# A change to a kernel

A Trainium2 kernel in raw Bass. Each change is traced through the code before it is run; then its result is given, and at the end why.

## The inputs

From the reference program:

~~~python
D_MODEL = 1024
BATCH = 1
SEQ = 256
DEPTH = 1
PLE_DIM = 256
GMLP_WIDTH = 1024
GMLP_GROUPS = 8
GMLP_CHUNK = 128
MOBA_HEADS = 8
MOBA_HEAD_DIM = 128
MOBA_WIDTH = MOBA_HEADS * MOBA_HEAD_DIM
MOBA_BLOCK = 256
MOBA_TOPK = 3
MOBA_QCHUNK = 32
REL_BUCKETS = 32
REL_MAX_DISTANCE = 1024
PEER_HEADS = 8
PEER_N_KEYS = 128
PEER_N_EXPERTS = PEER_N_KEYS * PEER_N_KEYS
PEER_TOPK = 16
PEER_KEY_DIM = 256
PEER_KEY_HALF = PEER_KEY_DIM // 2
PEER_TOK_CHUNK = 128
IN_WIDTHS = (GMLP_WIDTH, GMLP_WIDTH, MOBA_WIDTH, MOBA_WIDTH, MOBA_WIDTH, D_MODEL, D_MODEL)
IN_TOTAL = sum(IN_WIDTHS)
LN_EPS = 1e-5
NEG_INF = -1e30
_first_inputs = first_inputs
_narrow_inputs = first_inputs
DEPTH_2 = 2
N_MIXERS = 3
HEAD_DIM = 64
N_HEADS = D_MODEL // HEAD_DIM
D_FF = 4 * D_MODEL
ROPE_THETA = 10000.0
NORM_EPS = 1e-6
NEG_INF_2 = -1e30
NSA_KV_GROUPS = 4
NSA_CMP_LEN = 32
NSA_CMP_STRIDE = 16
NSA_CMP_HIDDEN = 4 * HEAD_DIM
NSA_SEL_LEN = 64
NSA_TOP_N = 16
NSA_WINDOW = 512
NSA_SEL_QBLOCK = 32
def setup_inputs(seed=0):
    out = dict(first_inputs(seed))
    for name, value in second_inputs(seed + 1).items():
        if name != "x":
            out[name + "_2"] = value
    for name, value in third_inputs(seed + 2).items():
        if name != "x":
            out[name + "_3"] = value
    return out
def setup_inputs(seed=0):
    import zlib
    import numpy as np
    out = dict(_drawn_inputs(seed))
    spreads = {}
    factors = {'norm_g_2': 8.0,
     'nsa_cmp_pos_2': 6.475,
     'fox_b_f_2': 3.433,
     'c_3': 3.462,
     'ada_w_3': 3.309,
     'ada_b_3': 8.0,
     'norm1_w_3': 8.0,
     'norm2_w_3': 8.0,
     'final_norm_w_3': 7.536,
     'm_w_in_3': 7.485,
     'm_i_bias_3': 24.396,
     'm_f_bias_3': 8.0,
     'm_conv_w_3': 8.0,
     'm_conv_b_3': 64.0,
     'm_norm_w_3': 8.0,
     'm_w_out_3': 7.55,
     'h_w_in_3': 6.355,
     'h_norm_w_3': 64.0,
     'h_w_out_3': 6.298,
     'ffn_w_gate_3': 6.019,
     'ffn_w_up_3': 5.619,
     'ffn_w_down_3': 5.657,
     'moe_router_3': 8.0,
     'moe_w_gate_3': 8.0,
     'moe_w_up_3': 7.524,
     'moe_w_down_3': 7.494}
    for name, (base, spread) in spreads.items():
        noise = np.random.default_rng([zlib.crc32(name.encode()), seed]).standard_normal(out[name].shape)
        drawn = base * np.exp(spread * noise) if base else spread * noise
        out[name] = jnp.asarray(drawn.astype(out[name].dtype))
    for name, factor in factors.items():
        out[name] = (out[name] * factor).astype(out[name].dtype)
    return out
~~~

## The kernel

This version passes the check below. Parts that the changes do not touch are left out, as marked.

~~~python
import math
from contextlib import ExitStack, contextmanager
import concourse.bass as bass
import numpy as np
from concourse import mybir
F32 = mybir.dt.float32
F32R = mybir.dt.float32r
BF16 = mybir.dt.bfloat16
U32 = mybir.dt.uint32
ALU = mybir.AluOpType
ACT = mybir.ActivationFunctionType
AX = mybir.AxisListType
P = 128
TOKENS = 256
# ... lines 15 to 25 left out
HEADS_A, HEADS_B, HEADS_C = 8, 16, 8
KEYS, TOPK, PEER_HEADS = 128, 16, 8
GROUPS, REP, HD = 4, 4, 64
# ... lines 29 to 32 left out
PLAIN = 3
# ... lines 34 to 43 left out
LOG_FLOOR = math.log(1e-30)
# ... lines 45 to 68 left out
    def product(w, step=WIDE):
# ... lines 70 to 185 left out
class Chain:
    def __init__(self, eng, sem):
        self.eng, self.sem, self.n = eng, sem, 0
    def __call__(self, ins):
        self.n += 1
        ins.then_inc(self.sem, 1)
        self.eng.wait_ge(self.sem, self.n)
# ... lines 193 to 233 left out
class Parts:
# ... lines 235 to 237 left out
        self.high_ready, self.split, self.block_used = high_ready, split, block_used
# ... lines 239 to 248 left out
    def high(self, act, end):
        for b in range(self.n_high, min(end, len(self.blocks))):
            if self.blocks[b][2] == 0:
                self.stream.wait(act, self.blocks[b][0])
            if b >= self.SLOTS:
                act.wait_ge(self.block_used, b - self.SLOTS + 1)
            act.activation(self.place(self.hi, b), self.raw(b), ACT.Copy).then_inc(self.high_ready, 1)
            self.n_high = b + 1
    def low(self, dve, end):
        for b in range(self.n_low, min(end, len(self.blocks))):
            dve.wait_ge(self.high_ready, b + 1)
            dve.tensor_tensor(self.place(self.lo, b), self.raw(b), self.place(self.hi, b), ALU.subtract).then_inc(self.split, 1)
            self.n_low = b + 1
# ... lines 262 to 279 left out
def build(nc, d, widths, offsets):
    ctx = ExitStack()
    with ctx:
# ... lines 283 to 286 left out
        def sbuf(name, shape, dt=F32, mem=ctx):
            return mem.enter_context(buffer(name, shape, dt))
# ... lines 289 to 291 left out
        def signals(*names):
            stage[0] += 1
            sems = [nc.alloc_semaphore(f"{n}_{stage[0]}") for n in names]
            if former:
                nc.clear_and_free_semaphores(former)
            former[:] = sems
            yield sems
        ring = sbuf("ring", [P, RING, CHUNK])
        x = sbuf("x", [P, TT, D])
        hT = sbuf("hT", [P, DK, TOKENS])
# ... lines 302 to 304 left out
        ones = sbuf("ones", [P, TOKENS])
# ... lines 306 to 354 left out
        PARTS = ("high_ready", "split", "block_used")
# ... lines 356 to 364 left out
        def parts_t(pe, weights, x_parts, at, ready, freed, x_ready=None):
# ... lines 366 to 382 left out
        def parts_n(pe, weights, x_parts, at, ready, freed, x_ready=None):
# ... lines 384 to 419 left out
        spare = sbuf("spare", [P, TT])
# ... lines 421 to 472 left out
        class PreNorm:
            SIGNALS = ("x_var_ready", "x_rstd_ready", "x_scaled", "x_turned", "x_turned_read", "x_act_hi",
# ... lines 475 to 480 left out
            def scale(self, dve):
                for t in range(TT):
                    variance(dve, x_squares, t, x_square_parts[0]).then_inc(self.var_ready, 1)
                for t in range(TT):
                    dve.wait_ge(self.rstd_ready, t + 1)
                    dve.tensor_scalar(self.xhat[:, t, :], x[:, t, :], rstd[:, t:t + 1], None, ALU.mult).then_inc(self.scaled, 1)
# ... lines 487 to 500 left out
            def split(self, dve):
                for b in range(DK):
                    dve.wait_ge(self.turned_read, b + 1)
                    if b % 2:
                        split_block(dve, hT, self.parts, b, self.part_hi, self.ready, b // 2)
                    else:
                        dve.wait_ge(self.act_hi, b // 2 + 1)
                        dve.tensor_tensor(self.parts[1][:, b, :], hT[:, b, :], self.parts[0][:, b, :],
                                          ALU.subtract).then_inc(self.ready, 1)
# ... lines 510 to 535 left out
        def mixers(mem):
            x_parts = token_parts(mem)
            uT, qT, kT = (sbuf(n, [P, DK, TOKENS], mem=mem) for n in ("uT", "qT", "kT"))
# ... lines 539 to 636 left out
            scale = float(P) ** -0.5
# ... lines 638 to 758 left out
        class HeadsT:
            SIGNALS = ("o_high_ready", "o_ready")
# ... lines 761 to 766 left out
            def high(self, act):
                for b in range(4):
                    act.activation(self.parts[0][:, 2 * b:2 * b + 2, :].rearrange("p k n -> p (k n)"), ps[:, 4 + b, :],
                                   ACT.Copy).then_inc(self.high_ready, 1)
            def low(self, dve):
                for b in range(4):
                    dve.wait_ge(self.high_ready, b + 1)
                    o = slice(2 * b, 2 * b + 2)
                    dve.tensor_tensor(self.parts[1][:, o, :].rearrange("p k n -> p (k n)"), ps[:, 4 + b, :],
                                      self.parts[0][:, o, :].rearrange("p k n -> p (k n)"), ALU.subtract).then_inc(self.ready, 2)
# ... lines 777 to 857 left out
        def feed_forward(kind, tiles, act_func, x_parts, gates=1, starts=True, stops=True, scale_by=None, work=None,
                         normalise=None, ahead=None):
# ... lines 860 to 943 left out
                    def step(j, i=None):
                        up(j + 1, i)
                        down(j, i)
# ... lines 947 to 968 left out
                    def step(j, i=None):
                        if kind == "peer" and j % GROUP == 1 and j > GROUP and (i is not None or j < tiles - KEPT + GROUP):
                            next_gates(j, i)
                        act.wait_ge(up_ready, later(j + 1, i))
                        if i is not None or j >= 2:
                            act.wait_ge(hidden_ready, later(j - 1, i))
                        act.activation(act_out[:, j % 2, :], ps[:, j % 2, 0:TOKENS], act_func).then_inc(acted, 1)
                        if i is not None or j + 2 < tiles:
                            split_up(j + 2, i)
                        if i is not None or j + 1 < tiles:
                            split_down(j + 1, i)
# ... lines 980 to 996 left out
                    def step(j, i=None):
                        b = j % 2
                        dve.wait_ge(acted, later(j + 1, i))
                        if i is not None or j >= 2:
                            dve.wait_ge(down_done, later(j - 1, i))
                        if kind == "relu2":
                            ins = dve.tensor_tensor(full[:, b, :], act_out[:, b, :], act_out[:, b, :], ALU.mult)
                        elif kind == "peer":
                            slot = j // GROUP % (KEPT // GROUP)
                            if j % GROUP == 0:
                                before = 16 * (j // KEPT + 1)
                                dve.wait_ge(gates_loaded[slot], before if i is None else i * (16 * turn // KEPT) + before)
                            blocks = lambda ap: ap.rearrange("p (b m) -> p b m", m=SPAN)
                            ins = dve.tensor_tensor(blocks(full[:, b, :]), blocks(act_out[:, b, :]), scale_by[:, slot, :, j % GROUP, :], ALU.mult)
                        elif kind == "swiglu":
                            ins = dve.tensor_tensor(full[:, b, :], act_out[:, b, :], ps[:, b, TOKENS:2 * TOKENS], ALU.mult)
                        else:
                            dve.tensor_tensor(act_out[:, b, :], act_out[:, b, :], scale_by[:, j % EXPERTS, :],
                                              ALU.mult).then_inc(scaled_ready, 1)
                            dve.wait_ge(scaled_ready, later(j + 1, i))
                            ins = dve.tensor_tensor(full[:, b, :], act_out[:, b, :], ps[:, b, TOKENS:2 * TOKENS], ALU.mult)
                        ins.then_inc(full_ready, 1)
                        dve.wait_ge(full_ready, later(j + 1, i))
                        dve.tensor_copy(hidden_hi[:, b, :], full[:, b, :]).then_inc(high_ready, 1)
                        dve.wait_ge(high_ready, later(j + 1, i))
                        dve.tensor_tensor(hidden_lo[:, b, :], full[:, b, :], hidden_hi[:, b, :], ALU.subtract).then_inc(hidden_ready, 1)
                        if i is not None or j + 2 < tiles:
                            split_up(j + 2, i)
                        if i is not None or j + 1 < tiles:
                            split_down(j + 1, i)
# ... lines 1027 to 1040 left out
        def peer(mem):
# ... lines 1042 to 1064 left out
            with ExitStack() as route:
                buf, p = params("peer", route)
                qT = sbuf("qT", [P, groups, TOKENS], mem=route)
# ... lines 1068 to 1410 left out
        def early_down(acted_of, gates, work):
            full = work[:, 1]
            first = stream.taken
            with signals("full_ready", "high_ready", "hidden_ready", "down_done", "down_hi_ready", "down_split") as (
# ... lines 1415 to 1445 left out
                def _(dve):
                    def scale(j):
                        tokens = lambda ap: ap.rearrange("p (b m) -> p b m", m=SPAN)
                        dve.tensor_tensor(tokens(full[:, j % 2, :]), tokens(acted_of(j)), gates[:, j // GROUP, :, j % GROUP, :],
                                          ALU.mult).then_inc(full_ready, 1)
# ... lines 1451 to 1564 left out
        def nsa(mem):
# ... lines 1566 to 1856 left out
            feed_forward("relu2", MLP_TILES, ACT.Relu, x_parts,
                         normalise=lambda *place: PreNorm(lambda b: col("norm_g", DK + b), x_parts, *place))
            post_norm(p["post2"])
        def fox(mem, buf_end):
            buf, p = params("fox", mem)
            x_parts = token_parts(mem)
            with ExitStack() as mix:
                qT = sbuf("qT", [P, DK, TOKENS], mem=mix)
                kT = sbuf("kT", [P, DK, TOKENS], mem=mix)
# ... lines 1866 to 1871 left out
                with signals("params_loaded", "t_ready", "t_read", "n_ready", "n_read", "act_step", "dve_step", "summed",
# ... lines 1873 to 1912 left out
                    def _(act):
                        weights.high(act, 4)
                        norm.columns(act)
                        for at in range(n_t):
# ... lines 1917 to 1923 left out
                            act.activation(out, ps[:, at % 4, 0:TOKENS], ACT.Copy,
                                           scale=HD ** -0.5 if b < DK else 1.0).then_inc(t_read, 1)
                            weights.high(act, b + 5)
                            if at == 7:
                                act.wait_ge(act_step, 1)
                                act.activation(forget[:, 1], forget[:, 1], ACT.Exp, scale=-1.0).then_inc(act_step, 1)
                                act.wait_ge(act_step, 2)
                                act.activation(forget[:, 1], forget[:, 1], ACT.Ln, bias=1.0).then_inc(act_step, 1)
# ... lines 1932 to 1937 left out
                    def _(dve):
# ... lines 1939 to 1944 left out
                        dve.scalar_tensor_tensor(forget[:, 1], forget[:, 0], -1.0, forget[:, 0], ALU.mult, ALU.max).then_inc(act_step, 1)
                        weights.low(dve, 12)
                        dve.wait_ge(act_step, 3)
                        step(dve.scalar_tensor_tensor(forget[:, 0], forget[:, 0], 0.0, forget[:, 1], ALU.min, ALU.subtract))
                        dve.tensor_tensor_scan(forget[:, 2], ones[0:HEADS_B, :], forget[:, 0], 0.0, ALU.mult, ALU.add).then_inc(summed, 1)
# ... lines 1950 to 1988 left out
            feed_forward("relu2", MLP_TILES, ACT.Relu, x_parts,
                         normalise=lambda *place: PreNorm(lambda b: col("norm_g", 3 * DK + b), x_parts, *place))
        def add_gated(gate, mixer=None, beside=None, ahead=None):
            with signals("n_ready", "n_read", "y_gated", "x_ready", "ahead_loaded", *PARTS, *(mixer.SIGNALS if mixer else ()),
                         *(beside.SIGNALS if beside else ())) as (
                    n_ready, n_read, y_gated, x_ready, ahead_loaded, *sems), ExitStack() as own:
                x_square_parts[0] = 1 if mixer is None else 2
                if mixer is not None:
                    weights = weight_parts("nn", sems[:len(PARTS)], own)
                    mixer.begin(sems[len(PARTS):], own)
# ... lines 1999 to 2001 left out
                if beside is not None:
                    beside.begin(sems[len(PARTS):])
# ... lines 2004 to 2063 left out
        class GateRows:
            SIGNALS = ("repeated", "repeated_read")
# ... lines 2066 to 2076 left out
            def keep(self, act, t):
                for n in (2 * t, 2 * t + 1):
                    act.wait_ge(self.repeated, n + 1)
                    act.activation(self.gates[n], ps[:, 1 + n % 3, :], ACT.Copy).then_inc(self.repeated_read, 1)
        class Modulation(GateRows):
            SIGNALS = (*GateRows.SIGNALS, "turned", "shifts_kept", "raised")
# ... lines 2083 to 2094 left out
            def keep(self, act, t):
                if t == 0:
                    act.wait_ge(self.turned, 1)
                    for q in range(4):
                        last = act.activation(self.shifts[:, :, :, q],
                                              ps[:, 0, q * ADA_ROWS:(q + 1) * ADA_ROWS].rearrange("p (n m) -> p n m", n=4)[:, :, 0:4],
                                              ACT.Copy)
                    last.then_inc(self.shifts_kept, 1)
                super().keep(act, t)
            def gains(self, pool):
                o, n = offsets["cols"]["norm_w"]
                scale = self.shifts[:, :, 2:4, :].rearrange("p n a q -> p n (a q)")
                pool.wait_ge(self.shifts_kept, 1)
                pool.tensor_tensor(self.gain[:], scale, ones[:, 0:n].rearrange("p (n k) -> p n k", k=DK), ALU.add).then_inc(self.raised, 1)
                pool.wait_ge(self.raised, 1)
                pool.tensor_tensor(self.gain[:], self.gain[:], cols[:, o:o + n].rearrange("p (n k) -> p n k", k=DK), ALU.mult)
        class HeadNorm:
            SIGNALS = ("o_squared", "o_var_ready", "o_rstd_ready", "o_normed", "o_step", "o_turned", "o_high_ready", "o_ready")
# ... lines 2113 to 2122 left out
            def operands(self, dve, weights):
# ... lines 2124 to 2131 left out
                for h in range(HEADS_C + 2):
# ... lines 2133 to 2139 left out
                    if b >= 0:
                        dve.wait_ge(self.high_ready, b + 1)
                        dve.scalar_tensor_tensor(self.parts[1][:, b, :], ps[:, b % 4, 0:TOKENS], col("head_w", self.first_w + b),
                                                 self.parts[0][:, b, :], ALU.mult, ALU.subtract).then_inc(self.ready, 1)
# ... lines 2144 to 2146 left out
            def high(self, act, weights):
                for b in range(DK):
                    act.wait_ge(self.turned, b + 1)
                    act.activation(self.parts[0][:, b, :], ps[:, b % 4, 0:TOKENS], ACT.Copy,
                                   scale=col("head_w", self.first_w + b)).then_inc(self.high_ready, 1)
                    if b in (2, 4):
                        weights.high(act, b // 2 + 2)
            def power(self, pool):
                pool.wait_ge(self.var_ready, 1)
                v = self.var[:].rearrange("p t h -> p (t h)")
                pool.tensor_tensor(v, v, minus_half[:, 0:TT * HEADS_C], ALU.pow).then_inc(self.rstd_ready, 1)
# ... lines 2158 to 2165 left out
        def mlstm(mem, x_parts, normalise):
            qkT = sbuf("qkT", [P, DK, TOKENS], mem=mem)
            v = sbuf("v", [P, TT, D], mem=mem)
            out_gate = sbuf("out_gate", [P, TT, D], mem=mem)
# ... lines 2170 to 2175 left out
            with ExitStack() as conv, signals(
# ... lines 2177 to 2184 left out
                weights = weight_parts("t.tnnnn", sems[:len(PARTS)], conv)
                norm = normalise(x_parts, sems[len(PARTS):], conv, out_gate)
# ... lines 2187 to 2205 left out
                def _(pe):
# ... lines 2207 to 2228 left out
                    def scores(p):
                        for h in (2 * p, 2 * p + 1):
# ... lines 2231 to 2233 left out
                            pe.matmul(ps[:, h % 2, P:TRI], q[:, P:TOKENS], k, start=True, stop=True).then_inc(scored, 1)
# ... lines 2235 to 2262 left out
                def _(act):
# ... lines 2264 to 2266 left out
                    for at in range(DK + 2):
                        act.wait_ge(t_ready, at + 1)
                        if at in (4, 5):
                            act.activation(gate_t[:, at - 4], ps[lanes, at % 4, 0:TOKENS], ACT.Identity,
                                           bias=col("i_bias" if at == 4 else "f_bias", rows=HEADS_C)).then_inc(t_read, 1)
# ... lines 2272 to 2275 left out
                        if at == 8:
                            act.wait_ge(act_step, 1)
                            act.activation(gate_t[:, 0], gate_t[:, 0], ACT.Tanh, scale=1.0 / IGATE_CAP).then_inc(act_step, 1)
                            act.activation(gate_t[:, 2], gate_t[:, 2], ACT.Exp, scale=-1.0).then_inc(act_step, 1)
                            act.wait_ge(act_step, 3)
                            act.activation(gate_t[:, 2], gate_t[:, 2], ACT.Ln, bias=1.0).then_inc(act_step, 1)
# ... lines 2282 to 2287 left out
                    act.activation(decay[:], ps[:, 2, 0:TT * HEADS_C].rearrange("p (t h) -> p t h", t=TT), ACT.Copy)
                    for n in range(HEADS_C // 2):
# ... lines 2290 to 2292 left out
                    for g, heads in enumerate(halves):
                        weights.high(act, DK + 11 + 4 * g)
                        act.wait_ge(biased, g + 1)
                        act.activation(least[:, heads[0]:heads[-1] + 1, :], top[:, heads[0]:heads[-1] + 1, :], ACT.Exp)
                        for h in heads:
                            for t in range(TT):
                                o = probs[h][:, part[t]]
                                last = act.activation(o, o, ACT.Exp, bias=top[:, h, t:t + 1])
                            if h % 2 == 1:
                                last.then_inc(exped, 1)
                                weights.high(act, DK + 12 + 4 * g if h == heads[1] else 0)
                    weights.high(act, 24)
                    for p in range(n_pairs):
                        act.wait_ge(divided, p + 1)
                        for h in (2 * p, 2 * p + 1):
                            o = probs[h][:, part[1]]
                            act.activation(o, o, ACT.Copy, scale=total[:, h, 1:2]).then_inc(far_ready, 1)
# ... lines 2310 to 2314 left out
                        if p < TT:
                            act.wait_ge(n_read, 4)
                            act.activation(out_gate[:, p, :], out_gate[:, p, :], ACT.Sigmoid)
                @block.vector
                def _(dve):
                    step = Chain(dve, dve_step)
                    norm.scale(dve)
                    weights.low(dve, 1)
                    norm.split(dve)
                    dve.memset(raw[:, :, 0:before], 0.0).then_inc(pad_ready, 1)
                    dve.wait_ge(pad_ready, 1)
                    for b in range(DK):
                        weights.low(dve, b + 5)
                        dve.wait_ge(t_read, b + 1 if b < 4 else b + 3)
                        if b == 4:
                            dve.scalar_tensor_tensor(gate_t[:, 2], gate_t[:, 1], -1.0, gate_t[:, 1], ALU.mult, ALU.max).then_inc(act_step, 1)
# ... lines 2331 to 2337 left out
                    dve.wait_ge(act_step, 4)
                    step(dve.scalar_tensor_tensor(gate_t[:, 1], gate_t[:, 1], 0.0, gate_t[:, 2], ALU.min, ALU.subtract))
                    dve.tensor_tensor_scan(gate_t[:, 3], ones[lanes, :], gate_t[:, 1], 0.0, ALU.mult, ALU.add).then_inc(summed, 1)
                    dve.wait_ge(summed, 1)
                    dve.scalar_tensor_tensor(gate_t[:, 4], gate_t[:, 0], IGATE_CAP, gate_t[:, 3], ALU.mult, ALU.subtract).then_inc(summed, 1)
                    for n in range(4):
                        out = v if n < 2 else out_gate
                        if n in (1, 2):
                            heads = halves[n - 1]
                            some = slice(heads[0], heads[-1] + 1)
                            for h in heads:
                                if h % 2 == 0:
                                    weights.low(dve, DK + 4 * n + 4 + h % 4 // 2)
# ... lines 2351 to 2354 left out
                            weights.low(dve, DK + 4 * n + 6)
# ... lines 2356 to 2359 left out
                            weights.low(dve, DK + 4 * n + 7)
# ... lines 2361 to 2363 left out
                        weights.low(dve, DK + 4 * n + 7)
                        dve.wait_ge(n_ready, n + 1)
                        dve.tensor_copy(out[:, :, n % 2 * WIDE:n % 2 * WIDE + WIDE], bank_n(n)).then_inc(n_read, 1)
                    for p in range(n_pairs):
                        dve.wait_ge(exped, p + 1)
                        s = total[:, 2 * p:2 * p + 2, :]
                        for h in (2 * p, 2 * p + 1):
                            dve.wait_ge(scored, h + 1)
# ... lines 2372 to 2385 left out
                def _(pool):
                    step = Chain(pool, pool_step)
                    norm.power(pool)
                    step(pool.memset(pick[:], 0.0))
                    pool.affine_select(out=pick[:], in_=pick[:], compare_op=ALU.not_equal, fill=1.0, base=0,
                                       pattern=[[-1, HEADS_C], [0, P]], channel_multiplier=1).then_inc(pick_ready, 1)
            return HeadNorm(v, out_gate, 0, x_parts)
        def hgrn2(mem, normalise):
            qT = sbuf("qT", [P, HEADS_C, TOKENS], mem=mem)
            kT = sbuf("kT", [P, HEADS_C, TOKENS], mem=mem)
# ... lines 2396 to 2407 stand in the diff
                @block.sync
                def _(sp):
                    stream.feed(sp, 8)
                @block.tensor
                def _(pe):
                    norm.turn(pe)
                    at = 0
                    for _ in range(4):
                        at = parts_t(pe, weights, x_parts, at, t_ready, t_read, norm.ready if at == 0 else None)
# ... lines 2417 to 2419 left out
                def _(act):
                    weights.high(act, 4)
                    norm.columns(act)
                    for at in range(16):
                        out, func = (qT, ACT.Silu) if at < 8 else (log_f, ACT.Copy)
                        weights.high(act, at + 4)
                        act.wait_ge(t_ready, at + 1)
                        act.activation(out[:, at % 8, :], ps[:, at % 4, 0:TOKENS], func).then_inc(t_read, 1)
# ... lines 2428 to 2443 stand in the diff
                    step = Chain(dve, dve_step)
# ... lines 2445 to 2493 stand in the diff
                            m = pairs_of[:, n, :].rearrange("p (g a w) -> p g a w", a=2, w=half)[:, :, 1, :]
                            step(pool.memset(m, 1.0))
                            step(pool.affine_select(out=m, in_=m, compare_op=ALU.is_ge, fill=0.0, base=0,
                                                    pattern=[[-2 * half, segs], [0, half]], channel_multiplier=1))
                            step(pool.affine_select(out=m, in_=m, compare_op=ALU.is_ge, fill=0.0, base=half - 1,
                                                    pattern=[[2 * half, segs], [0, half]], channel_multiplier=-1))
                        step(pool.tensor_copy(pairs_of[:, 7, :], ident[:]))
# ... lines 2501 to 2527 stand in the diff
                                if n == PLAIN:
                                    dve.wait_ge(kept, 2 * (PLAIN - 1) + t)
                                else:
                                    dve.wait_ge(placed, 2 * (n - PLAIN - 1) + t + 1)
                                for b in range(2):
# ... lines 2533 to 2543 stand in the diff
                                place(n - 1)
                        place(7)
                        place(8)
                    @block.scalar
                    def _(act):
                        def keep(n):
                            half = levels[n]
                            for t in range(TT if n else 1):
                                act.wait_ge(scored, 2 * n + t + 1)
                                for b in range(2):
                                    got = ps[:, 4 * (n % 2) + 2 * t + b, :].rearrange("p (h n) -> p h n", h=4)
                                    if n == 0:
                                        last = act.activation(weight_far[:, 4 * b:4 * b + 4, :], got, ACT.Copy)
                                        continue
                                    for o in range(0, P, 2 * half):
                                        last = act.activation(weight[o:o + half, t, 4 * b:4 * b + 4, o + half:o + 2 * half],
                                                              got[o:o + half, :, o + half:o + 2 * half], ACT.Copy)
                                if n:
# ... lines 2562 to 2580 stand in the diff
                                elif n >= PLAIN + 2:
                                    pe.wait_ge(placed, 2 * (n - 2 - PLAIN) + t + 1)
                                for h in range(HEADS_C):
                                    s, u = (0, 1) if n == 0 else (t, t)
                                    if n == 0 and t == 1:
# ... lines 2586 to 2592 stand in the diff
                                if n == 0 and t == 1:
                                    continue
                                last.then_inc(scored, 1 if n else 2)
                with nc.Block() as block:
                    @block.tensor
                    def _(pe):
                        for h in range(HEADS_C):
                            out = [ps[:, 4 + 2 * t + h // 4, h % 4 * P:h % 4 * P + P] for t in range(TT)]
                            val = [v[:, s, h * P:h * P + P] for s in range(TT)]
# ... lines 2602 to 2607 stand in the diff
                         "placed_ready", "gate_parts_ready", "picked_ready", "tables_ready", "unit_made", "sel_made", "sel_kept",
                         "slot_gate_ready", "gathered", "gather_kept", "up_high", "up_split", "down_high", "down_split",
                         "up_half", "acted", "hid_ready", "turned", "hidden_high", "hidden_ready", "down_done", "y_high", "y_split",
                         "scattered", "dve_step", "pool_step", "router_loaded", "chunk_0", "chunk_1", "chunk_2", "chunk_3", "chunk_4",
                         *PreNorm.SIGNALS) as (
                    logits_ready, nat_ready, nat_high, nat_split, shares_ready, exped, assigned_ready, ranked,
# ... lines 2614 to 2616 left out
                    scattered, dve_step, pool_step, router_loaded, *sems), ExitStack() as own:
# ... lines 2618 to 2653 left out
                act_out = hT[:, 0, :].rearrange("p (a n) -> p a n", a=2)
                hid = hT[:, 1, :].rearrange("p (a n) -> p a n", a=2)
                flat = ring[:].rearrange("p a n -> p (a n)")
                xhat = flat[:, RING * CHUNK - TT * D:].rearrange("p (t n) -> p t n", t=TT)
                norm = normalise(norm_sems, own, xhat)
                block = own.enter_context(nc.Block())
# ... lines 2660 to 2705 left out
                def _(pe):
# ... lines 2707 to 2709 left out
                    for t in range(TT):
                        for k in range(DK):
                            last = pe.matmul(ps[:, 4 + t, 0:EXPERTS], hT[:, k, t * P:t * P + P], router[:, k, :],
# ... lines 2713 to 2821 left out
                def _(dve):
                    step = Chain(dve, dve_step)
                    def up_low(g, half):
                        dve.wait_ge(up_high, 2 * g + half + 1)
                        dve.tensor_tensor(up_part(up_lo, g, half), raw_up(g, half), up_part(up_hi, g, half), ALU.subtract).then_inc(up_split, 1)
# ... lines 2827 to 2840 left out
                    dve.tensor_tensor(share[:], best[:, :, 0:2], best[:, :, 0:1].broadcast_to([P, TT, 2]), ALU.subtract).then_inc(shares_ready, 1)
# ... lines 2842 to 2849 left out
                    for b in range(4):
                        dve.wait_ge(nat_high, b + 1)
                        o = slice(b % 2 * WIDE, b % 2 * WIDE + WIDE)
                        dve.tensor_tensor(nat_lo[:, b // 2, o], ps[:, b, :], nat_hi[:, b // 2, o], ALU.subtract).then_inc(nat_split, 1)
# ... lines 2854 to 2858 left out
                    dve.wait_ge(exped, 1)
# ... lines 2860 to 2881 left out
                    dve.tensor_tensor(share_parts[:, :, :, 1], slot_share[:], share_parts[:, :, :, 0], ALU.subtract).then_inc(gate_parts_ready, 1)
# ... lines 2883 to 2885 left out
                    def down_low(g):
                        dve.wait_ge(down_high, g + 1)
                        dve.tensor_tensor(down_lo[:, g % 2, :], chunk(g)[:, 2 * D:], down_hi[:, g % 2, :], ALU.subtract).then_inc(down_split, 1)
                    def slot_y_low(s):
                        dve.wait_ge(y_high, s + 1)
                        dve.tensor_tensor(halves(slot_y_lo[:]), ps[:, 2:4, :], halves(slot_y_hi[:]), ALU.subtract).then_inc(y_split, 1)
# ... lines 2892 to 2906 left out
                    for g in range(tiles):
                        s, j = g // EXPERT_TILES, g % EXPERT_TILES
                        dve.wait_ge(hidden_high, g + 1)
                        dve.tensor_tensor(hidden_lo[:, g % 2, :], turned_bank, hidden_hi[:, g % 2, :], ALU.subtract).then_inc(hidden_ready, 1)
# ... lines 2911 to 2924 left out
                def _(act):
# ... lines 2926 to 2964 left out
                    act.activation(share[:], share[:], ACT.Exp).then_inc(exped, 1)
# ... lines 2966 to 3002 left out
        def second_and_third(mem):
# ... lines 3004 to 3012 left out
            def norm(n, x_parts, sems, mem, xhat=None):
                return PreNorm(lambda b: gain[:, n, b:b + 1], x_parts, sems, mem,
# ... lines 3015 to 3080 left out
~~~

## The check

Each version is built for the chip and then run in the instruction-level simulator with its race detector on. The run must end, and the outputs must be finite and agree with the reference within bounds. A version can fail by a data race, a semaphore race, a deadlock, NaN or inf, wrong values, a read of memory that it has not written, or a refusal by the build. The simulator fills memory that was never written with NaN and refuses most reads of bytes that still belong to an earlier tile.

## Change 1, to the kernel above

~~~diff
--- before.py
+++ after.py
@@ -2396,12 +2396,35 @@
             cum = sbuf("cum", [P, HEADS_C, TOKENS], mem=mem)
             v = sbuf("v", [P, TT, D], mem=mem)
             out_gate = sbuf("out_gate", [P, TT, D], mem=mem)
+            decayed = mem.enter_context(ExitStack())
+            q_dec = [sbuf("q_dec", [P, HEADS_C, TOKENS], mem=decayed)]
+            k_dec = [sbuf("k_dec", [P, HEADS_C, TOKENS], mem=decayed)]
+            diff = hT[:].rearrange("p k n -> p (k n)").rearrange("p (a n) -> p a n", a=2)
+            levels = [P >> n for n in range(8)]
+            def split(a, half):
+                return a.rearrange("p h (g a w) -> p (h g) a w", a=2, w=half)
+            def decays(dve, n):
+                half = levels[n]
+                c = split(cum[:], half)
+                ref = c[:, :, 0, half - 1:half].broadcast_to([P, HEADS_C * P // half, half])
+                dve.tensor_tensor(diff[:, 0, :].rearrange("p (g w) -> p g w", w=half), c[:, :, 1, :], ref, ALU.subtract)
+                return dve.tensor_tensor(diff[:, 1, :].rearrange("p (g w) -> p g w", w=half), ref, c[:, :, 0, :], ALU.subtract)
+            def scale_q(dve, n):
+                half = levels[n]
+                e = diff[:].rearrange("p a (g w) -> p a g w", w=half)
+                return dve.tensor_tensor(split(q_dec[n % 2][:], half)[:, :, 1, :], split(qT[:], half)[:, :, 1, :], e[:, 0], ALU.mult)
+            def scale_k(dve, n):
+                half = levels[n]
+                e = diff[:].rearrange("p a (g w) -> p a g w", w=half)
+                return dve.tensor_tensor(split(k_dec[n % 2][:], half)[:, :, 0, :], split(kT[:], half)[:, :, 0, :], e[:, 1], ALU.mult)
             own = ExitStack()
             x_parts = token_parts(own)
-            with own, signals("t_ready", "t_read", "n_ready", "n_read", "g_copied", "act_step", "dve_step", *PARTS, *PreNorm.SIGNALS) as (
-                    t_ready, t_read, n_ready, n_read, g_copied, act_step, dve_step, *sems):
+            with own, signals("t_ready", "t_read", "n_ready", "n_read", "g_copied", "act_step", "dve_step", "diff_ready", "exped",
+                              "scaled", "scored", "kept", "placed", "pool_step", "zeroed", "masks_ready", *PARTS, *PreNorm.SIGNALS) as (
+                    t_ready, t_read, n_ready, n_read, g_copied, act_step, dve_step, diff_ready, exped,
+                    scaled, scored, kept, placed, pool_step, zeroed, masks_ready, *sems):
                 weights = weight_parts("ttttnnnn", sems[:len(PARTS)], own)
-                norm = normalise(x_parts, sems[len(PARTS):], own)
+                norm = normalise(x_parts, sems[len(PARTS):], own, out_gate)
                 log_f = cum
                 soft = hT
                 block = own.enter_context(nc.Block())
@@ -2428,16 +2451,22 @@
                     act.wait_ge(t_read, 16)
                     weights.high(act, 20)
                     act.activation(kT[:], log_f[:], ACT.Sigmoid, scale=-1.0)
+                    weights.high(act, 21)
+                    act.activation(soft[:], log_f[:], ACT.Abs).then_inc(act_step, 1)
                     weights.high(act, 22)
-                    act.activation(soft[:], log_f[:], ACT.Abs).then_inc(act_step, 1)
-                    weights.high(act, 24)
                     act.wait_ge(act_step, 1)
                     act.activation(soft[:], soft[:], ACT.Exp, scale=-1.0).then_inc(act_step, 1)
-                    weights.high(act, 26)
+                    weights.high(act, 23)
                     act.wait_ge(act_step, 2)
                     act.activation(soft[:], soft[:], ACT.Ln, bias=1.0).then_inc(act_step, 1)
+                    weights.high(act, 28)
+                    act.wait_ge(diff_ready, 1)
+                    act.activation(diff[:], diff[:], ACT.Exp).then_inc(exped, 1)
+                    weights.high(act, 31)
+                    act.wait_ge(diff_ready, 2)
+                    act.activation(diff[:], diff[:], ACT.Exp).then_inc(exped, 1)
                     weights.high(act, 32)
-                    act.wait_ge(g_copied, 1)
+                    act.wait_ge(n_read, 4)
                     act.activation(out_gate[:], out_gate[:], ACT.Silu)
                 @block.vector
                 def _(dve):
@@ -2445,49 +2474,56 @@
                     norm.scale(dve)
                     weights.low(dve, 1)
                     norm.split(dve)
-                    for n in range(4):
+                    def keep(n):
                         out = v if n < 2 else out_gate
-                        weights.low(dve, 16 + 4 * n + 7)
                         dve.wait_ge(n_ready, n + 1)
                         dve.tensor_copy(out[:, :, n % 2 * WIDE:n % 2 * WIDE + WIDE], bank_n(n)).then_inc(n_read, 1)
-                        if n == 1:
-                            dve.wait_ge(act_step, 3)
-                            for h in range(0, HEADS_C, 4):
-                                f = log_f[:, h:h + 4, :]
-                                last = dve.scalar_tensor_tensor(f, f, 0.0, soft[:, h:h + 4, :], ALU.min, ALU.subtract)
-                                weights.low(dve, 28 + h // 4)
-                            step(last)
-                            step(dve.tensor_scalar(log_f[:], log_f[:], LOG_FLOOR, None, ALU.max))
-                            weights.low(dve, 30)
-                            for h in range(HEADS_C):
-                                last = dve.tensor_tensor_scan(cum[:, h, :], ones[:], log_f[:, h, :], 0.0, ALU.mult, ALU.add)
-                                if h % 4 == 3:
-                                    weights.low(dve, 31 + h // 4)
-                    dve.wait_ge(n_read, 4)
-                    dve.memset(spare[:], 0.0).then_inc(g_copied, 1)
+                    weights.low(dve, 23)
+                    keep(0)
+                    dve.wait_ge(act_step, 3)
+                    for h in range(0, HEADS_C, 4):
+                        f = log_f[:, h:h + 4, :]
+                        last = dve.scalar_tensor_tensor(f, f, 0.0, soft[:, h:h + 4, :], ALU.min, ALU.subtract)
+                        weights.low(dve, 24 + h // 4)
+                    step(last)
+                    step(dve.tensor_scalar(log_f[:], log_f[:], LOG_FLOOR, None, ALU.max))
+                    for h in range(HEADS_C):
+                        last = dve.tensor_tensor_scan(cum[:, h, :], ones[:], log_f[:, h, :], 0.0, ALU.mult, ALU.add)
+                        if h == 3:
+                            weights.low(dve, 26)
+                    weights.low(dve, 27)
+                    step(last)
+                    keep(1)
+                    decays(dve, 0).then_inc(diff_ready, 1)
+                    weights.low(dve, 29)
+                    dve.wait_ge(exped, 1)
+                    scale_q(dve, 0)
+                    weights.low(dve, 30)
+                    scale_k(dve, 0).then_inc(scaled, 1)
+                    weights.low(dve, 31)
+                    keep(2)
+                    dve.wait_ge(scaled, 1)
+                    decays(dve, 1).then_inc(diff_ready, 1)
+                    weights.low(dve, 32)
+                    keep(3)
                 @block.gpsimd
                 def _(pool):
                     norm.power(pool)
+                    pool.memset(k_dec[0][:, :, P:TOKENS], 0.0)
+                    pool.memset(q_dec[0][:, :, 0:P], 0.0)
             with ExitStack() as att:
                 weight = sbuf("weight", [P, TT, HEADS_C, P], mem=att)
                 weight_far = sbuf("weight_far", [P, HEADS_C, P], mem=att)
-                q_dec = sbuf("q_dec", [P, 2, HEADS_C, TOKENS], mem=att)
-                k_dec = sbuf("k_dec", [P, 2, HEADS_C, TOKENS], mem=att)
-                diff = hT[:].rearrange("p k n -> p (k n)").rearrange("p (a n) -> p a n", a=2)
-                levels = [P >> n for n in range(8)]
+                q_dec.append(sbuf("q_dec", [P, HEADS_C, TOKENS], mem=att))
+                k_dec.append(sbuf("k_dec", [P, HEADS_C, TOKENS], mem=att))
                 pair_bits = sbuf("pair_bits", [P, 2, D], mem=att)
                 pairs_of = pair_bits[:, 0, :].rearrange("p (n t) -> p n t", n=8)
                 pairs_bit = pair_bits[:, 1, :].bitcast(U32).rearrange("p (n t) -> p n t", n=8)
-                with signals("diff_ready", "exped", "scaled", "scored", "kept", "placed", "pool_step", "zeroed", "masks_ready") as (
-                        diff_ready, exped, scaled, scored, kept, placed, pool_step, zeroed, masks_ready), nc.Block() as block:
-                    def split(a, half):
-                        return a.rearrange("p h (g a w) -> p (h g) a w", a=2, w=half)
+                with nc.Block() as block:
                     @block.gpsimd
                     def _(pool):
                         step = Chain(pool, pool_step)
-                        pool.memset(k_dec[:, 0, :, P:TOKENS], 0.0).then_inc(zeroed, 1)
                         pool.memset(weight[:], 0.0).then_inc(zeroed, 1)
-                        pool.memset(split(k_dec[:, 1], P // 2)[:, :, 1, :], 0.0).then_inc(zeroed, 1)
                         step(pool.memset(pairs_of, 0.0))
                         for n, half in enumerate(levels[1:]):
                             segs = P // (2 * half)
@@ -2501,27 +2537,6 @@
                         pool.tensor_copy(pairs_bit, pairs_of).then_inc(masks_ready, 1)
                     @block.vector
                     def _(dve):
-                        step = Chain(dve, dve_step)
-                        def decays(n):
-                            half = levels[n]
-                            c = split(cum[:], half)
-                            ref = c[:, :, 0, half - 1:half].broadcast_to([P, HEADS_C * P // half, half])
-                            if n >= 1:
-                                dve.wait_ge(scaled, n)
-                            dve.tensor_tensor(diff[:, 0, :].rearrange("p (g w) -> p g w", w=half), c[:, :, 1, :], ref, ALU.subtract)
-                            dve.tensor_tensor(diff[:, 1, :].rearrange("p (g w) -> p g w", w=half), ref, c[:, :, 0, :],
-                                              ALU.subtract).then_inc(diff_ready, 1)
-                        def scale(n):
-                            half = levels[n]
-                            dve.wait_ge(exped, n + 1)
-                            if n >= 2:
-                                dve.wait_ge(scored, 2 * (n - 2) + 2)
-                            if n in (2, 3):
-                                dve.wait_ge(zeroed, 2 * n - 3)
-                            e = diff[:].rearrange("p a (g w) -> p a g w", w=half)
-                            dve.tensor_tensor(split(q_dec[:, n % 2], half)[:, :, 1, :], split(qT[:], half)[:, :, 1, :], e[:, 0], ALU.mult)
-                            dve.tensor_tensor(split(k_dec[:, n % 2], half)[:, :, 0, :], split(kT[:], half)[:, :, 0, :], e[:, 1],
-                                              ALU.mult).then_inc(scaled, 1)
                         def place(n):
                             for t in range(TT):
                                 dve.wait_ge(scored, 2 * n + t + 1)
@@ -2533,11 +2548,15 @@
                                     got = ps[:, 4 * (n % 2) + 2 * t + b, :].rearrange("p (h n) -> p h n", h=4)
                                     last = dve.copy_predicated(weight[:, t, 4 * b:4 * b + 4, :], spread(pairs_bit[:, n - 1, :], 1, 4), got)
                                 last.then_inc(placed, 1)
-                        decays(0)
-                        for n in range(8):
-                            scale(n)
+                        for n in range(1, 8):
+                            dve.wait_ge(exped, n + 1)
+                            if n >= 2:
+                                dve.wait_ge(scored, 2 * (n - 2) + 2)
+                            scale_q(dve, n)
+                            scale_k(dve, n).then_inc(scaled, 1)
                             if n + 1 < 8:
-                                decays(n + 1)
+                                dve.wait_ge(scaled, n + 1)
+                                decays(dve, n + 1).then_inc(diff_ready, 1)
                             if n == PLAIN + 1:
                                 dve.wait_ge(masks_ready, 1)
                             if n > PLAIN:
@@ -2562,19 +2581,20 @@
                                     last.then_inc(kept, 1)
                             if n == 0:
                                 last.then_inc(kept, 2)
-                        for n in range(8):
+                        keep(0)
+                        for n in range(2, 8):
                             act.wait_ge(diff_ready, n + 1)
                             act.activation(diff[:], diff[:], ACT.Exp).then_inc(exped, 1)
                             if n == 2:
-                                act.wait_ge(zeroed, 2)
-                            if 1 <= n <= PLAIN:
+                                act.wait_ge(zeroed, 1)
+                            if n <= PLAIN:
                                 keep(n - 1)
                     @block.tensor
                     def _(pe):
                         for n in range(9):
                             if n < 8:
                                 pe.wait_ge(scaled, n + 1)
-                            q, k = (q_dec[:, n % 2], k_dec[:, n % 2]) if n < 8 else (qT, kT)
+                            q, k = (q_dec[n % 2], k_dec[n % 2]) if n < 8 else (qT, kT)
                             for t in range(TT):
                                 if 2 <= n < PLAIN + 2:
                                     pe.wait_ge(kept, 2 * (n - 2) + t + 1)
@@ -2586,7 +2606,7 @@
                                         break
                                     out = ps[:, 4 * (n % 2) + 2 * t + h // 4, h % 4 * P:h % 4 * P + P]
                                     q_t = q[:, h, u * P:u * P + P]
-                                    if 0 < n < 8:
+                                    if 0 < n < 3:
                                         out, q_t = (a.rearrange("p (g a w) -> p g a w", a=2, w=levels[n])[:, :, 1, :] for a in (out, q_t))
                                     m = levels[1] if n == 1 else P
                                     last = pe.matmul(out[0:m], k[:, h, s * P:s * P + m], q_t, start=True, stop=True)
@@ -2602,6 +2622,7 @@
                             pe.matmul(out[0], weight[:, 0, h, :], val[0], start=True, stop=True, skip_group_check=True)
                             pe.matmul(out[1], weight_far[:, h, :], val[0], start=True, stop=False, skip_group_check=True)
                             pe.matmul(out[1], weight[:, 1, h, :], val[1], start=False, stop=True, skip_group_check=True)
+            decayed.close()
             return HeadNorm(v, out_gate, DK, token_parts(mem))
         def mixture(normalise, scratch):
             with signals("logits_ready", "nat_ready", "nat_high", "nat_split", "shares_ready", "exped", "assigned_ready", "ranked",
~~~

### Trace

1. The hunks in order.
- H1: `q_dec[0]` and `k_dec[0]`, each [P, 8, 256] fp32, are allocated early in `decayed`. `diff`, `levels`, `split`, `decays`, `scale_q` and `scale_k` are hoisted. The attention semaphores join the first `signals`. `normalise` takes `out_gate` as `xhat`.
- H2: ACT gains two `Exp` passes on `diff` (levels 0, 1). `Silu` waits on `n_read` 4 in place of `g_copied`.
- H3: DVE is unrolled and runs `decays(0)`, `scale_q/k(0)` and `decays(1)` in block 1. Pool zeroes `k_dec[0][:, :, P:]` and `q_dec[0][:, :, 0:P]`.
- H3, further on: `q_dec[1]` and `k_dec[1]` are allocated in `att`. Two `k_dec` memsets go, so `zeroed` counts only `weight`.
- H4, H5: the DVE helpers go, with the waits `zeroed` 1 and 3. The loop runs n = 1..7.
- H6: ACT calls `keep(0)` first and loops from 2, with `zeroed` 1. PE indexes lists.
- H7: the matmul's half view holds for `0 < n < 3`, no longer `0 < n < 8`.
- H8: `decayed.close()`.

2. Semaphore counts. Block 1 ends with `diff_ready` 2, `exped` 2, `scaled` 1. In block 2, DVE n=1 passes `exped` 2, raises `scaled` to 2, waits for 2, and `decays(2)` makes `diff_ready` 3. ACT n=2 waits `diff_ready` 3 and makes `exped` 3, which DVE n=2 needs. At n=7 DVE needs `exped` 8, given by ACT n=7 after `decays(7)` from DVE n=6. PE needs `scaled` 1 to 8. Each semaphore has one incrementing engine, and the counts agree.

3. Can block 1 deadlock? ACT runs `weights.high(act, 28)` (blocks 23..27) before `diff_ready` 1. DVE before `decays(0)` needs `low(27)`, so blocks up to 26, and `keep(1)` needs `n_ready` 2, the products over blocks 20..23. DVE's `low(29)` needs block 28, which ACT makes in `high(31)` after the first `Exp`; that `Exp` needs only `diff_ready` 1, already raised. `low(32)` needs block 31, made after the second `Exp`, which needs `decays(1)`, issued just before. The slot count behind `block_used` is left out. No cycle shows in the printed lines.

4. `diff` aliases `hT`, as does `soft`. `decays(0)` overwrites `soft` after `step(last)` on the `scalar_tensor_tensor` pair that reads it, and after `act_step` 3. It reads `cum` after `step(last)` on the scans. `decays(1)` overwrites `diff` after `dve.wait_ge(scaled, 1)`, as the old `decays` did. The second `Exp` follows `diff_ready` 2. These orders hold.

5. `scale_k(0)` reads `kT`, written by the `Sigmoid` with no increment of its own. The `Abs` behind it on ScalarE raises `act_step`, and the Trainium skill, "PSUM — Partial Sum Buffer", calls the ScalarE queue strict FIFO; DVE has waited for `act_step` 3. `qT` is covered by `act.wait_ge(t_read, 16)` ahead of those increments. The in-place update of `log_f` already leaned on the same chain.

6. `out_gate` as `xhat`: `norm.scale` writes it, `norm.turn` reads it on PE (body left out), and `keep(2)` overwrites it only after `n_ready` 3, which follows the whole chain through `norm.ready`. `Silu` waits for `n_read` 4, raised by `keep(3)`. The ACT increments of `n_read`, if any, would lie in left-out lines; the printed ones are DVE's four.

7. Pool's new memsets touch `k_dec[0]` tokens 128..255 and `q_dec[0]` tokens 0..127. Level 0 has `half` 128: `scale_q` writes tokens 128..255, `scale_k` tokens 0..127. The ranges are disjoint, and the first reads of the zeros come in block 2. So buffer 0 of both is fully written.

8. Who writes `q_dec[1]` before each read? No memset names it.
- Level 1, `half` 64: `scale_q` writes `[:, :, 1, :]`, tokens 64..127 and 192..255. PE n=1 uses the half view and reads only those.
- Level 3, `half` 16, buffer `3 % 2 = 1`: `scale_q` writes tokens 16..31, 48..63, 80..95 and so on.
- PE n=3: `0 < n < 3` is false, so `q_t = q[:, h, u * P:u * P + P]` is read whole. For t=0 that is tokens 0..127.
- Tokens 0..15 and 32..47 lie in the first half at level 1 and in a first half at level 3. For t=1 the same holds for tokens 128..143 and 160..175.

Nothing has written those columns of `q_dec[1]` when the moving operand of the first n=3 matmul reads them. The old code never read them unwritten, since the half view held up to n=7. The memset added for `q_dec[0]` serves the whole reads at n=4 and 6; its twin for buffer 1 is absent.

9. Who writes `k_dec[1]`? The line `pool.memset(split(k_dec[:, 1], P // 2)[:, :, 1, :], 0.0)` is removed.
- Level 1 writes tokens 0..63 and 128..191. PE n=1 has `m = levels[1]` = 64 and reads `k[:, h, s * P:s * P + 64]`, all written.
- Level 3 writes first halves: 0..15, 32..47, 64..79, 96..111.
- PE n=3 has `m = P` and reads tokens 0..127. Tokens 80..95 and 112..127 are in neither set.

So the stationary operand of the same matmul (n=3, t=0, h=0) also reads bytes not written under that name.

10. What lies in those bytes? `q_dec[1]` and `k_dec[1]` are allocated in `att` after `own` closed, while `decayed` stays open. `own` held `x_parts` and the weight parts, and earlier stages freed much more before. The order in `att` is `weight` (2·8·128·4 = 8192 B), `weight_far` (4096 B), then the two 8192 B buffers. The allocator `buffer` is left out, so the address is not derived. The space was released by earlier tensors of a long kernel, so the bytes most likely still belong to an earlier tile, and the simulator refuses such a read. If they were never written, they hold the NaN fill.

11. Would the garbage reach the result if read? At n=3 `place(3)` copies by `pairs_bit[:, 2, :]`, which selects keys in first halves and queries in second halves, so rows and columns from unwritten bytes are masked out. That limits the numeric harm but does not undo the read.

12. Remaining places. `keep(0)` waits `scored` 1 and writes `weight_far`, which needs no zeroing. `keep(1)` at n=2 follows `zeroed` 1, the `weight` memset. `keep(2)` reads second-half columns, written under the n=2 half view. The dropped `zeroed` waits on DVE guarded memsets that moved to block 1 or vanished. For n ≥ 3 each matmul writes 128 columns in one bank with `start=True, stop=True`, which is legal. Block 1 holds 16 KiB more and drops a separate `xhat` of 8 KiB; the total cannot be formed from the printed lines.

13. Weighing. Counts, waits and operands close in steps 2 to 7 and 12. A refusal for space is possible but unsupported. The fault of steps 8 and 9 occurs on every schedule: the first matmul of level 3 reads columns of `q_dec[1]` and `k_dec[1]` that no instruction wrote. The forecast is a read of unwritten or stale memory, with NaN on the way as the second reading.

Verdict before the run: it reads memory that it has not written, or goes out of bounds (chance of passing: 6 in 100).

### Result

The version read memory that it had not written, or went out of bounds.

~~~text
RuntimeError: Attempt to read data for sbuf tensor k_dec_2 (id: 215) accessed memory that's potentially conflicting with
  - weight_hi_11 (line 288, 
~~~

## Trying a fix

Step 9 of the trace found this fault: `k_dec_2` is likely the `k_dec[1]` buffer in `att`, and `weight_hi_11` is the tensor that used its bytes before. The message is cut after that entry. `q_dec[1]` has the twin gap of step 8, so both need zeros before level 3.

~~~diff
--- before.py
+++ after.py
@@ -2525,4 +2525,6 @@
                         step = Chain(pool, pool_step)
                         pool.memset(weight[:], 0.0).then_inc(zeroed, 1)
+                        pool.memset(split(k_dec[1][:], P // 2)[:, :, 1, :], 0.0).then_inc(zeroed, 1)
+                        pool.memset(split(q_dec[1][:], P // 2)[:, :, 0, :], 0.0).then_inc(zeroed, 1)
                         step(pool.memset(pairs_of, 0.0))
                         for n, half in enumerate(levels[1:]):
@@ -2553,4 +2555,6 @@
                             if n >= 2:
                                 dve.wait_ge(scored, 2 * (n - 2) + 2)
+                            if n == 3:
+                                dve.wait_ge(zeroed, 3)
                             scale_q(dve, n)
                             scale_k(dve, n).then_inc(scaled, 1)
~~~

The two memsets fill exactly the halves that level 1 leaves, so they touch no byte of its writes or reads. DVE waits for `zeroed` 3 before level 3 overwrites some zeros, and PE's whole reads follow through `scaled` 4. ACT's wait for `zeroed` 1 still counts the `weight` memset, which stays first. Pool waits on nothing of DVE here, so no cycle forms, and no space is added. A fault that the refusal hid, in left-out lines, remains possible. Chance of passing: 86 in 100.

The patched version passed the check.

The run confirms that the two memsets and the wait for `zeroed` 3 give every byte of `q_dec[1]` and `k_dec[1]` that level 3 reads a writer; the patched version was not run on a chip. This cures the fault that the check reports and keeps the whole change; by step 11 the zeros change no product that is selected; DVE's wait at `n == 3` is needed, since `scale_q` and `scale_k` overwrite some zeros there. Neither memset was tested alone. Tying `k_dec_2` to `att` rests on left-out lines.

## Why change 1 failed

The check sets the rule: the simulator refuses most reads of bytes that still belong to an earlier tile, even where their products are masked later. Before the change, the dropped `k_dec[:, 1]` memset and the half view up to `n == 7` protected these reads.

By the code, a stale key column feeds only its own product row and a stale query column its own product column, which `pairs_bit` leaves out by step 11. Likely only the checker objects; not run on a chip.

The trace in hindsight. Step 9 decided it, and its tokens recount correctly. Step 8's further fault, the read of unwritten columns of `q_dec[1]`, is absent from the patched version, which keeps the whole read but zeroes those first halves; that it fails alone is not run. Step 10 guessed, with `buffer` left out, that the bytes belonged to an earlier tile; the message confirms it for `k_dec[1]` and rules out the NaN reading there. The space doubt of step 12 is settled, since the build went through. Steps 3 and 6 rested on left-out lines; the patched version keeps block 1 unchanged and passes. Step 11's masking was not run with stale bytes.

To carry over. When a change removes a memset of a double-buffered operand or widens a matmul's view of it, list for each buffer the columns that are written before each matmul and compare them with the whole range that the matmul reads, masked columns included.
